# A change to a kernel

A Trainium2 kernel in raw Bass. Each change is traced through the code before it is run; then its result is given, and at the end why.

## The inputs

From the reference program:

~~~python
D_MODEL = 1024
BATCH = 1
SEQ = 256
DEPTH = 2
GRID_W = 64
CTX_LEN = 256
EPS = 1e-6
ROPE_BASE = 10000.0
F32 = jnp.float32
ML_HEADS = 4
ML_QK = 128
ML_V = 256
ML_CHUNK = 64
ML_QKW = ML_HEADS * ML_QK
ML_W = ML_HEADS * ML_V
SSD_HEADS = 16
SSD_P = 64
SSD_N = 64
SSD_GROUPS = 2
SSD_HPG = SSD_HEADS // SSD_GROUPS
SSD_CONV = 5
SSD_CHUNK = 64
SSD_W = SSD_HEADS * SSD_P
SSD_GN = SSD_GROUPS * SSD_N
SSD_XBC = SSD_W + 2 * SSD_GN
MLA_HEADS = 8
MLA_NOPE = 64
MLA_ROPE = 32
MLA_V = 64
MLA_Q_RANK = 384
MLA_KV_RANK = 256
MLA_SCALE = (MLA_NOPE + MLA_ROPE) ** -0.5
Q_BLOCK = 128
RW_HEADS = 16
RW_N = 64
RW_DECAY_RANK = 64
RW_A_RANK = 64
RW_GATE_RANK = 128
RW_W = RW_HEADS * RW_N
N_EXPERTS = 16
N_GROUPS = 4
EXPERTS_PER_GROUP = N_EXPERTS // N_GROUPS
TOP_K = 2
EXPERT_FF = 512
AB_SPLITS = (ML_QKW, ML_QKW, ML_W, ML_W, 2 * ML_HEADS, 2 * ML_HEADS, SSD_W, SSD_XBC, 2 * SSD_HEADS)
AB_IN = sum(AB_SPLITS)
AB_OUT = ML_W + SSD_W
MLA_IN = sum(MLA_SPLITS)
RW_IN = sum(RW_SPLITS)
~~~

The reference program's inputs, by name, type and shape:

~~~text
x: float32 [1, 256, 1024]
c: float32 [1, 1024]
ctx: float32 [1, 256, 1024]
c_ctx: float32 [1024]
w_mod: float32 [2, 1024, 6144]
b_mod: float32 [2, 6144]
norm_g: float32 [2, 4, 1024]
ab_w_in: float32 [1, 1024, 5424]
ab_w_out: float32 [1, 2048, 1024]
ml_i_bias: float32 [1, 2, 4]
ml_f_bias: float32 [1, 2, 4]
ml_norm: float32 [1, 1024]
ssd_conv_w: float32 [1, 5, 1280]
ssd_conv_b: float32 [1, 1280]
ssd_dt_bias: float32 [1, 2, 16]
ssd_a_log: float32 [1, 2, 16]
ssd_d: float32 [1, 16]
ssd_norm: float32 [1, 1024]
cd_w_in: float32 [1, 1024, 4128]
cd_w_out: float32 [1, 1536, 1024]
mla_qn: float32 [1, 384]
mla_w_uq: float32 [1, 384, 768]
mla_kvn: float32 [1, 256]
mla_w_ukv: float32 [1, 256, 1024]
rw_mu: float32 [1, 3456]
rw_w0: float32 [1, 2, 1024]
rw_w2: float32 [1, 2, 64, 1024]
rw_a0: float32 [1, 2, 1024]
rw_a2: float32 [1, 2, 64, 1024]
rw_g2: float32 [1, 128, 1024]
rw_kk: float32 [1, 1024]
rw_ka: float32 [1, 1024]
rw_rk: float32 [1, 16, 64]
rw_ln: float32 [1, 1024]
router_w: float32 [1024, 16]
router_bias: float32 [16]
exp_w_gate: float32 [2, 16, 1024, 512]
exp_w_up: float32 [2, 16, 1024, 512]
exp_w_down: float32 [2, 16, 512, 1024]
sh_w_gate: float32 [2, 1024, 512]
sh_w_up: float32 [2, 1024, 512]
sh_w_down: float32 [2, 512, 1024]
~~~

## The kernel

This version passes the check below. Parts that the changes do not touch are left out, as marked.

~~~python
from contextlib import ExitStack
import numpy as np
import concourse.bass as bass
from concourse import mybir
F32 = mybir.dt.float32
F32R = mybir.dt.float32r
ALU = mybir.AluOpType
ACT = mybir.ActivationFunctionType
AX = mybir.AxisListType
P = 128
D = 1024
KD = D // P
# ... lines 13 to 24 left out
L = 64
# ... lines 26 to 48 left out
def constants():
# ... lines 50 to 69 left out
    one = np.ones((P, 2, 8, L), np.float32)
    one[:, 0, :, 0] = 0
    one[:, 1, :, L - 1] = 0
    c["restart"] = one.reshape(P, 2, 8 * L)
# ... lines 74 to 81 left out
class Steps:
    def __init__(self, known):
        self.known, self.new, self.block = known, {}, 0
    def name(self, label):
        return label if label[0] == "let go" else (self.block, label)
# ... lines 87 to 99 left out
    def wait_ge(self, sem, value):
        if sem is not None and self.waited.get(id(sem), 0) < value:
            self.waited[id(sem)] = value
            self.e.wait_ge(sem, value)
def program(nc, A, out, known):
    steps = Steps(known)
    with ExitStack() as ctx:
# ... lines 107 to 111 left out
        dve_done, pool_done = semaphore("vector_steps_done"), semaphore("gpsimd_steps_done")
# ... lines 113 to 149 left out
        with nc.sbuf_tensor("arena", [P, 35000], F32) as arena:
# ... lines 151 to 206 left out
        for n_, c_ in (("rv", C_RV), ("r", C_R)):
# ... lines 208 to 220 left out
        def stream_weights(last):
            while issued[0] <= min(last + NSLOT, len(pieces) - 1):
                i = issued[0]
                if i >= NSLOT:
                    sp.wait_ge(*at(("let go", i - NSLOT)))
# ... lines 226 to 228 left out
        def let_go(key):
            return ("let go", piece_at[key])
# ... lines 231 to 281 left out
        def vadd(o, a, b):
            return nc.vector.tensor_tensor(o, a, b, ALU.add)
# ... lines 284 to 292 left out
        class Norm:
            def __init__(self, tag, n, cols, dim, at_, sums, spread, rooms=4):
# ... lines 295 to 297 left out
                self.sq = region(at_, rooms, T)
                self.root = region(at_ + rooms * T, P)[:, 0:cols // 4]
# ... lines 300 to 438 left out
        def add_bias(l, r0, r1, dst, o):
            b0 = VEC["b_mod"] + 48 * l
            bias = vec[:, b0 + r0:b0 + r1].unsqueeze(2).to_broadcast([P, r1 - r0, 2])
            dve.step(vadd(dst, o[:, 2 * r0:2 * r1].rearrange("p (m s) -> p m s", s=2), bias))
        def scale_of(l, a):
# ... lines 444 to 447 left out
            else:
                nc.vector.scalar_tensor_tensor(moda[:, a], x, 1.0, g, ALU.add, ALU.mult).then_inc(dve_done, dve.tick("moda"))
        def modulation():
# ... lines 451 to 470 left out
            def dve_():
# ... lines 472 to 479 left out
                for j in range(6):
                    k, s, c = shift_job(j)
                    nc.vector.tensor_scalar(a_u_plain[:, k, c], a_u_plain[:, k, c], moda[:, 0, k, s:s + 1], mod[:, k, s:s + 1],
                                            ALU.mult, ALU.add).then_inc(dve_done, dve.tick())
# ... lines 484 to 530 left out
        def residual_modulated(r, v, y, a, shift, dst, c0=0, beside=None, sp_=None):
# ... lines 532 to 547 left out
            def dve_():
                r.invert()
                r.spread_landed(dve)
                for k in range(KD):
# ... lines 552 to 555 left out
                    vadd(h[:, k, c0:T], h[:, k, c0:T], y[:, k, c0:T]).then_inc(dve_done, dve.tick(("h", k)))
# ... lines 557 to 684 left out
        def soft(x, tmp, out, sign, tag):
# ... lines 686 to 688 left out
            dve.step(v.tensor_scalar(tmp[2], tmp[1], 1.0, None, ALU.add), (tag, "1+e"))
            dve.step(v.tensor_scalar(tmp[0], tmp[2], -1.0, 1e-30, ALU.add, ALU.max))
# ... lines 691 to 695 left out
            dve.step(vadd(tmp[3], tmp[3], tmp[0]))
            dve.step(v.tensor_scalar(tmp[0], x, 0.0, None, ALU.max if sign > 0 else ALU.min))
            dve.step(nc.vector.tensor_tensor(out, tmp[0], tmp[3], ALU.add if sign > 0 else ALU.subtract))
# ... lines 699 to 703 left out
        def scans(src, dst_f, dst_b, op, first):
            n = src[0].shape[0]
            unit = (ones if op == ALU.add else zeros)[0:n, 0:1]
            how = (ALU.mult, ALU.add) if op == ALU.add else (ALU.add, ALU.max)
# ... lines 708 to 719 left out
        def project_rest():
# ... lines 721 to 726 left out
            def mlstm_rows():
                dve.step(nc.vector.memset(zeros[:], 0.0))
                dve.step(nc.vector.tensor_scalar(x, x, a_bias[0:8, 0:1], None, ALU.add))
                f = a_gates[0:8, 1, :]
                dve.step(nc.vector.tensor_scalar(f, f, a_bias[0:8, 1:2], None, ALU.add))
                soft(f, tmp, lf, -1, "lf")
                scans((lf, lf), bf, bb, ALU.add, 0.0)
# ... lines 734 to 737 left out
                for b, m, e in ((bf, mf, 0), (bb, mb, 1)):
                    dve.step(vadd(tmp[0], b, m))
                    dve.step(nc.vector.tensor_scalar(a_em[:, e], tmp[0], -87.0, None, ALU.max), ("m", e))
                dve.step(nc.vector.tensor_scalar(a_negm, a_negm, -1.0, None, ALU.mult))
            def ssd_rows():
                dve.step(nc.vector.tensor_scalar(raw, raw, a_bias[:, 2:3], None, ALU.add))
# ... lines 744 to 746 left out
                scans((la, la), a_brow[:, 0], a_brow[:, 1], ALU.add, 0.0)
                dve.step(nc.vector.tensor_copy(dt_rows, dt), "B rows")
            def convolution():
                for f in range(10):
# ... lines 751 to 753 left out
                    for t in range(CONV):
                        w = col("ssd_conv_w", 10 * t + f)
                        if t == 0:
                            dve.step(nc.vector.tensor_scalar(o, a_xbc[:, f, :, t:t + 256], w, col("ssd_conv_b", f), ALU.mult, ALU.add))
                        else:
                            dve.step(nc.vector.scalar_tensor_tensor(o, a_xbc[:, f, :, t:t + 256], w, o, ALU.mult, ALU.add), ("conv", f, t))
# ... lines 760 to 884 left out
        def mlstm():
# ... lines 886 to 932 left out
            def act_():
# ... lines 934 to 941 left out
                for it in range(n):
                    hd, d = head(it)
                    for i, t in enumerate(tile_order[d]):
                        if it + 1 < n:
                            exponentials_row(it + 1, i)
                        at_ = 4 * it + i
                        if d == 0:
                            act.wait_ge(*at(("inv", at_)))
                            nc.scalar.activation(token_tile(it, t), tile_bank(it, i)[:, 0:MLV], ACT.Copy, scale=head_inv[:, at_:at_ + 1]).then_inc(
                                act_done, act.tick(("tile out", at_)))
                        else:
                            act.wait_ge(*at(("tile out", at_)))
# ... lines 954 to 957 left out
            def dve_():
                def mask(it):
# ... lines 960 to 962 left out
                    vadd(ps[4], ps[3], a_mask[:, it % 2]).then_inc(dve_done, dve.tick(("masked", it)))
# ... lines 964 to 971 left out
                def finish_tile(it, i):
                    hd, d = head(it)
                    t, at_ = tile_order[d][i], 4 * it + i
                    dve.wait_ge(*at(("num", it, i)))
                    inv, den = head_inv[:, at_:at_ + 1], tile_bank(it, i)[:, MLV:MLV + 1]
                    dve.step(nc.vector.tensor_tensor(inv, c_em[:, d, t, d * MLH + hd:d * MLH + hd + 1], den, ALU.max))
                    dve.step(nc.vector.scalar_tensor_tensor(inv, den, -1.0, inv, ALU.mult, ALU.max))
                    dve.step(nc.vector.reciprocal(inv, inv), ("inv", at_))
                    if d == 1:
                        o = token_tile(it, t)
                        dve.wait_ge(*at(("tile out", 4 * (it - 1) + t)))
                        nc.vector.scalar_tensor_tensor(o, tile_bank(it, i)[:, 0:MLV], inv, o, ALU.mult, ALU.add).then_inc(
                            dve_done, dve.tick(("tile out", at_)))
# ... lines 985 to 1073 left out
        def ssd():
# ... lines 1075 to 1114 left out
            def dve_():
                def mask(it):
# ... lines 1117 to 1120 left out
                    vadd(masked[:, it % 2], ps[it % 4], a_mask[:, it % 2]).then_inc(dve_done, dve.tick(("masked", it)))
# ... lines 1122 to 1136 left out
            def read_pair(p):
                dve.wait_ge(*at(("y", 4 * p + 3)))
                x = xs(p, 0, T)
                dve.step(nc.vector.scalar_tensor_tensor(x, x, a_cols[:, 16 + p:17 + p], halves_of(ps[4 + p % 2]),
                                                        ALU.mult, ALU.add), ("y read", p))
# ... lines 1142 to 1288 left out
        def moe_block(l, c0, next_norm=None):
# ... lines 1290 to 1321 left out
            def sp_():
# ... lines 1323 to 1341 left out
                for k in range(2):
                    sp.wait_ge(*at(("let go", piece_at[("sh", l, k)])))
                load_half(2, 0, third)
                load_half(2, 1, third)
                sp.wait_ge(*at(("let go", piece_at[("sh", l, 2)])))
# ... lines 1347 to 1372 left out
            def pe_():
# ... lines 1374 to 1436 left out
                for t in range(nt if l == 0 else 0):
                    pe.wait_ge(*at(("y scaled", t)))
                    for k in range(KD):
                        at_ = 256 * (k % 2) + P * (t % 2)
                        m = nc.tensor.transpose(ps[4 * (t // 2) + k // 2][:, at_:at_ + P], m_ysh[:, t, k * P:(k + 1) * P], ident[:])
# ... lines 1442 to 1573 left out
            def rank_of(x, out, a, tag):
# ... lines 1575 to 1581 left out
                dve.step(vadd(g_, g_, e_))
                dve.step(v.tensor_reduce(out, g_, AX.X, ALU.add))
            def route_masks():
                v = nc.vector
                dve.wait_ge(*at("affinities"))
                dve.step(vadd(flat16[sel], flat16[aff], m_bias.unsqueeze(1).to_broadcast([P, nt, NE])))
# ... lines 1588 to 1592 left out
                dve.step(v.tensor_reduce(pair_sum, t16[late], AX.X, ALU.add))
# ... lines 1594 to 1597 left out
                dve.step(v.tensor_reduce(tiny[:, 2, :, 0:1], flat16[weight], AX.X, ALU.add))
                dve.step(v.reciprocal(tiny[:, 3, :, 0:1], tiny[:, 2, :, 0:1]))
                dve.step(vmul(flat16[gates], flat16[weight], tiny[:, 3, :, 0:1].to_broadcast([P, nt, NE])))
            def route_slots():
# ... lines 1602 to 1609 left out
                dve.step(v.tensor_reduce(more, over, AX.X, ALU.add))
                dve.step(v.tensor_tensor_scan(upto, ones[:, 0:NE], more, 0.0, ALU.mult, ALU.add))
                dve.step(vadd(upto, upto, number))
                dve.step(vsub(start, upto, more))
                dve.step(v.tensor_scalar(start, start, float(BLOCK), 1.0, ALU.mult, ALU.add))
                dve.step(v.tensor_tensor(flat16[late], pos, start.unsqueeze(1).to_broadcast([P, nt, NE]), ALU.add), "positions used")
# ... lines 1616 to 1618 left out
                dve.step(v.tensor_reduce(s, flat16[slot1], AX.X, ALU.add))
                dve.step(vsub(b, s, a))
                dve.step(v.tensor_scalar(slots[:, 0:nt, :], slot_rows, -1.0, None, ALU.add), "slots")
                used, expert, new = block_row[:, 0, :], block_row[:, 0, :], block_row[:, 1, :]
                dve.step(v.tensor_scalar(end, upto, 1.0, None, ALU.add))
# ... lines 1624 to 1626 left out
                dve.step(v.tensor_reduce(expert, by_block, AX.X, ALU.add))
# ... lines 1628 to 1631 left out
                for i, x in ((0, a), (1, b)):
                    dve.step(v.tensor_tensor(flat16[late], flat16[slot1], x.to_broadcast([P, nt, NE]), ALU.is_equal))
                    dve.step(vmul(flat16[late], flat16[late], flat16[gates]))
                    dve.step(v.tensor_reduce(slot_gates[:, 0:nt, i:i + 1], flat16[late], AX.X, ALU.add), "tables used")
            def dve_():
                one = nc.vector.scalar_tensor_tensor
# ... lines 1638 to 1667 left out
                for t in range(nt):
                    y = m_ysh[:, t, :]
                    dve.wait_ge(y_gathered[t], 32 * (l + 1) if t < 2 else 32)
                    for a in range(2):
                        dve.step(one(y, m_yg[:, t, a, :], slot_gates[:, t, a:a + 1], y, ALU.mult, ALU.add), ("y", t))
# ... lines 1673 to 1679 left out
                for s, c, ci in segments(c0):
                    dve.wait_ge(*at(("y turned", ci.stop // P - 1)))
                    for k in range(KD):
                        y = ps[4 * (ci.start // 256) + k // 2][:, 256 * (k % 2):256 * (k % 2) + 256]
                        one(h[:, k, c], y, moda[:, 3, k, s:s + 1], h[:, k, c], ALU.mult, ALU.add).then_inc(dve_done, dve.tick("h", ("h", s, k)))
# ... lines 1685 to 1687 left out
            def finish_rows():
                one, o = nc.vector.scalar_tensor_tensor, m_yg
                for half in range(2):
                    dve.wait_ge(*at(("gain", half)))
                for t in range(nt):
# ... lines 1693 to 1696 left out
                    for half in range(2):
                        c = slice(512 * half, 512 * half + 512)
                        one(o[:, t, 0, c], o[:, t, 0, c], roots[:, t:t + 1], m_htok[:, t, c], ALU.mult, ALU.add).then_inc(
# ... lines 1700 to 1746 left out
        def project_mla():
# ... lines 1748 to 1780 left out
            def dve_():
# ... lines 1782 to 1790 left out
                vadd(n_kr[r, 0, lat], n_kr[r, 0, lat], n_kr[r, 1, lat]).then_inc(dve_done, dve.tick())
# ... lines 1792 to 1816 left out
        def attention_heads():
# ... lines 1818 to 1836 left out
            def dve_():
                one = nc.vector.scalar_tensor_tensor
                for hd in range(AH):
# ... lines 1840 to 1842 left out
                    one(t, o[r, 0:NL], ASCALE, b_rope[r, 0, :], ALU.mult, ALU.mult).then_inc(dve_done, dve.tick())
                    dve.step(one(n_qh[r, hd, :], o[r2, 0:NL], ASCALE, b_rope[r2, 1, :], ALU.mult, ALU.mult), ("q read", hd))
                    vadd(n_qh[r, hd, :], n_qh[r, hd, :], t).then_inc(dve_done, dve.tick())
# ... lines 1846 to 1932 left out
        def project_rwkv():
# ... lines 1934 to 2022 left out
            def dve_():
                for i, x in enumerate(("rw_w0", "rw_a0")):
                    nc.vector.tensor_scalar(half_bias[:, i], vec[:, VEC[x]:VEC[x] + 16], 0.5, None, ALU.mult).then_inc(dve_done, dve.tick())
                nc.vector.tensor_scalar(ka1, vec[:, VEC["rw_ka"]:VEC["rw_ka"] + 8], -0.5, 1.0, ALU.mult, ALU.add).then_inc(dve_done, dve.tick())
                nc.vector.tensor_scalar(ka_half, vec[:, VEC["rw_ka"]:VEC["rw_ka"] + 8], 0.5, None, ALU.mult).then_inc(dve_done, dve.tick())
                dve.wait_ge(*at("pads"))
                for j, (_, _, dst, m) in enumerate(jobs):
# ... lines 2030 to 2033 left out
                    one = nc.vector.scalar_tensor_tensor
                    dve.step(vadd(t, x[:, :, 0:256], x[:, :, 2:258]))
                    dve.step(one(t, t, 0.5, x[:, :, 1:257], ALU.mult, ALU.subtract))
                    dve.step(one(o, t, col("rw_mu", m), x[:, :, 1:257], ALU.mult, ALU.add), ("mixed", j))
# ... lines 2038 to 2042 left out
                    if 0 <= k < 4 if j < 19 else 4 <= k < KD:
                        dve.wait_ge(*at(("kspread", k)))
                        one(b_kk[:, k, :], b_k[:, k, :], col("rw_kk", k), ps[3 + k % 4], ALU.mult, ALU.mult).then_inc(dve_done, dve.tick(("kn", k)))
# ... lines 2046 to 2062 left out
        def staging(d):
# ... lines 2064 to 2067 left out
            s = {n_: at(i) for i, n_ in enumerate(
                ("a0", "a1", "r0", "r1", "vt", "Ot", "RB", "RK", "D", "Dt", "D2", "D2t", "T", "S", "A", "t", "Pinv", "AK", "bt", "kt"))}
            s["W"] = (scratch[:] if d == 0 else arena[:, 0:512]).rearrange("p (h t) -> p h t", t=L)
            s.update(b=s["A"], k=s["t"], T1=s["T"], T2=s["T"], T4=s["T"], T8=s["T"], K2t=s["W"])
            s.update(D4=s["D"], D4t=s["Dt"], K4t=s["D2"], D8t=s["D2t"], N=s["D"], KN=s["Dt"], Nt=s["D2"], N2=s["Ot"],
                     V1=s["D2t"], V2=s["D2"], U=s["D2"])
# ... lines 2074 to 2077 left out
        natural = ("a", "b", "k", "r", "S", "Y", "z", "za", "D4", "D4t", "K4t", "T2", "N", "KN", "Nt", "V1")
        banks_taken, bank_user = [0], [{}, {}]
        rounds = []
        def rwkv_round(n, main, front):
            seg, i = main or (None, None)
            next_seg, j = front or (None, None)
            now = [dict(s, a=s[f"a{n % 2}"], r=s[f"r{n % 2}"], end=s[f"end{n % 2}"], sw=s[f"a{1 - n % 2}"], G=s[f"r{1 - n % 2}"],
# ... lines 2085 to 2087 left out
            def at_(label):
                return at((n,) + label)
            def at_last(label):
                return at((n - 1,) + label)
            def view(d, n_):
                return ps[4 * d + bank_no[n_]].rearrange("p (h t) -> p h t", t=L)
# ... lines 2094 to 2101 left out
            def take(n_, *users):
                bank_no[n_] = banks_taken[0] % 4
                banks_taken[0] += 1
                for d in range(2):
                    for m, user in bank_user[d].get(bank_no[n_], ()):
                        pe.wait_ge(*at((m, user + " read", d)))
                    bank_user[d][bank_no[n_]] = tuple((n, u) for u in users or (n_,))
            def ready(d, *labels):
                for label in labels:
                    pe.wait_ge(*at_((label, d)))
            def from_last(d, *labels):
                for label in labels:
                    pe.wait_ge(*at_last((label, d)))
            four = (0, 0), (1, 1), (0, 1), (1, 0)
            def head(n_, a, b, d, p, hf, start, stop):
                rows = half(d, hf, a)
                assert rows == half(d, hf, b)
                return nc.tensor.matmul(view(d, n_)[half(d, hf, n_), p, :], now[d][a][rows, p, :], now[d][b][rows, p, :], start=start, stop=stop)
            def both(n_, *pairs):
                for p in range(8):
                    for q, (a, b) in enumerate(pairs):
                        for d, hf in four:
                            m = head(n_, a, b, d, p, hf, q == 0, q == len(pairs) - 1)
                m.then_inc(pe_done, pe.tick((n, n_ + " product", 0), (n, n_ + " product", 1)))
            def opening(n_, a, b):
                for p in range(8):
                    for d, hf in four:
                        m = head(n_, a, b, d, p, hf, p == 0, False)
                m.then_inc(pe_done, pe.tick((n, n_ + " opened")))
            def adding(n_, *pairs):
                pe.wait_ge(*at_((n_ + " opened",)))
                for p in range(8):
                    for q, (a, b) in enumerate(pairs):
                        for d, hf in four:
                            m = head(n_, a, b, d, p, hf, False, p == 7 and q == len(pairs) - 1)
                m.then_inc(pe_done, pe.tick((n, n_ + " product", 0), (n, n_ + " product", 1)))
            def each(n_, a, b, d):
                for p in range(8):
                    for hf in range(2):
                        m = head(n_, a, b, d, p, hf, True, True)
                m.then_inc(pe_done, pe.tick((n, n_ + " product", d)))
            def turned(n_, x):
                for p in range(8):
                    for d, hf in four:
                        rows = slice(64 * hf, 64 * hf + 64)
                        m = nc.tensor.matmul(view(d, n_)[half(d, hf, n_), p, :], x[d][rows, p, :], ident[rows, rows], start=True, stop=True)
                m.then_inc(pe_done, pe.tick((n, n_ + " product", 0), (n, n_ + " product", 1)))
            def low_rank(n_, w, x):
                for p in range(8):
                    for d, hf in four:
                        rows, c = slice(64 * d, 64 * d + 64), first_column(next_seg, j, d)
                        m = nc.tensor.matmul(view(d, n_)[64 * hf:64 * hf + 64, p, :], w[rows, p * P + 64 * hf:p * P + 64 * hf + 64],
                                             x[rows, c:c + L], start=True, stop=True)
                m.then_inc(pe_done, pe.tick((n, n_ + " product", 0), (n, n_ + " product", 1)))
            def pe_decay():
                take("z")
                low_rank("z", b_w2, b_tw)
            def pe_first():
                take("X", "D")
                for d in range(2):
                    from_last(d, "a", "b")
                both("X", ("b", "a"))
            def pe_second():
                take("Xt", "Ot")
                both("Xt", ("a", "b"))
            def pe_round():
                following = rounds[n + 1] if front else None
                if not main:
                    pe_decay()
                if main:
                    take("AK")
                    for d in range(2):
                        from_last(d, "k")
                    both("AK", ("k", "a"))
                    if seg == 1:
                        take("RK")
                        for d in range(2):
                            from_last(d, "r")
                        both("RK", ("k", "r"))
                    take("D2")
# ... lines 2182 to 2188 stand in the diff
                        take("RB")
                        both("RB", ("b", "r"))
                    take("D4")
# ... lines 2192 to 2198 stand in the diff
                        ready(d, "K2t", "T1")
                    both("T2", ("K2t", "T1"))
                    take("bt")
                    turned("bt", [s["b"] for s in st])
                    take("kt")
                    turned("kt", [s["k"] for s in st])
                if front:
                    take("za")
                    low_rank("za", b_a2, b_al)
                if main:
                    take("D8t")
                    for d in range(2):
                        ready(d, "D4", "D4t")
                    both("D8t", ("D4", "D4t"))
                    take("T4")
                    for d in range(2):
                        ready(d, "K4t", "T2")
                    both("T4", ("K4t", "T2"))
                    take("vt")
                    turned("vt", [chunk(b_v, seg, i, d) for d in range(2)])
                    take("T8")
                    for d in range(2):
                        ready(d, "D8t", "T4")
                        each("T8", "D8t", "T4", d)
                    take("W")
# ... lines 2224 to 2230 stand in the diff
                    for d in range(2):
                        from_last(d, "S")
                    adding("W", ("a", "S"))
                    take("Nt")
                    both("Nt", ("T8", "Ot"))
                    take("V1")
                    for d in range(2):
                        ready(d, "W")
                    both("V1", ("T8", "W"))
                if front:
                    following["pe first"]()
                if main:
                    take("N2")
                    for d in range(2):
                        ready(d, "N", "Nt")
                    both("N2", ("Nt", "N"))
                    take("V2")
                    for d in range(2):
                        ready(d, "KN", "V1")
                    both("V2", ("KN", "V1"))
                if front:
                    following["pe second"]()
                if seg == 1:
                    take("Y")
                    opening("Y", "S", "r")
                if main:
                    take("U")
                    for d in range(2):
                        ready(d, "N2", "V2")
                        each("U", "N2", "V2", d)
                    if front and following["front"]:
                        following["pe decay"]()
                    for d in range(2):
                        ready(d, "U", "bt", "kt", "RB", "RK")
                    if seg == 1:
                        adding("Y", ("U", "RB"), ("vt", "RK"))
                    take("S")
                    both("S", ("bt", "U"), ("kt", "vt"))
                elif following["front"]:
                    following["pe decay"]()
            def act_round():
                def fn(d, label, o, x, f=ACT.Copy, **kw):
                    nc.scalar.activation(o, x, f, **kw).then_inc(act_done, act.tick((n, label, d)))
                def copied(n_, ds=(0, 1)):
                    for d in ds:
                        act.wait_ge(*at_((n_ + " product", d)))
                        nc.scalar.activation(now[d][n_], view(d, n_), ACT.Copy).then_inc(act_done, act.tick((n, n_, d), (n, n_ + " read", d)))
                def squashed(n_, d, dst, i):
                    act.wait_ge(*at_((n_ + " product", d)))
                    for p in range(8):
                        m = nc.scalar.activation(now[d][dst][:, p, :], view(d, n_)[:, p, :], ACT.Tanh, scale=0.5,
                                                 bias=half_bias[:, i, 8 * d + p:8 * d + p + 1])
                    m.then_inc(act_done, act.tick((n, n_ + " read", d), (n, "tanh " + n_, d)))
                def decays(d):
                    s = now[d]
                    act.wait_ge(*at_(("G-sw", d)))
                    fn(d, "next end", s["next_end"], s["G"][:, :, (L - 1) * (1 - d)], ACT.Exp, scale=-LWC)
                    fn(d, "Pinv", s["Pinv"], s["G"], ACT.Exp, scale=LWC)
                    fn(d, "Pexc", s["Pexc"], s["Pexc"], ACT.Exp, scale=-LWC)
                    if next_seg == 1:
                        act.wait_ge(*at_(("next end", d)))
                        fn(d, "Pinc", s["Pinc"], s["G"], ACT.Exp, scale=-LWC)
                if front:
                    for d in range(2):
                        squashed("z", d, "sw", 0)
                        act.wait_ge(*at_(("tanh z", d)))
                        fn(d, "sw", now[d]["sw"], now[d]["sw"], scale=0.5, bias=0.5)
                if main:
                    copied("D2")
                    copied("D2t")
                    for d in range(2):
                        act.wait_ge(*at_(("T1", d)))
                    copied("D4")
                    copied("D4t")
                    copied("T2", (0,))
                if front:
                    decays(0)
                    decays(1)
                if main:
                    copied("bt")
                    copied("kt")
                if front:
                    for d in range(2):
                        squashed("za", d, "A", 1)
                if main:
                    copied("D8t")
                    copied("T4", (0,))
                    copied("vt")
                    copied("N")
                    copied("W", (0,))
                    copied("Nt")
                    copied("V1", (0,))
                    copied("N2")
                    copied("V2", (0,))
            def go(ins, d, *names):
                dve.step(ins, *[(n, n_, d) for n_ in names])
            def mask(d, k):
                return b_rmask[:, d, k, :].unsqueeze(1).to_broadcast([P, 8, L])
            def masked(n_, source, d, k, *names):
                dve.wait_ge(*at_((source + " product", d)))
                go(vmul(now[d][n_], view(d, source), mask(d, k)), d, n_, *names)
            one_of_heads = stackid[:].unsqueeze(1).to_broadcast([P, 8, L])
# ... lines 2333 to 2338 stand in the diff
                    dve.wait_ge(*at_last(("V2 product", d)))
                    masked("Dt", "Xt", d, 4)
                for d in range(2):
                    go(vadd(now[d]["T1"], now[d]["D"], one_of_heads), d, "T1")
            def dve_third():
                for d in range(2):
                    dve.wait_ge(*at_last(("U product", d)))
                    masked("Ot", "Xt", d, 5, "Ot read")
            def dve_round():
                v = nc.vector
                following = rounds[n + 1] if front else None
                def scan_decay(d):
                    s = now[d]
                    dve.wait_ge(*at_(("sw", d)))
                    flat = [x.rearrange("p h t -> p (h t)") for x in (s["G"], b_restart[:, d].rearrange(
                        "p (h t) -> p h t", t=L), s["sw"])]
                    if d:
# ... lines 2356 to 2365 stand in the diff
                def sum_of(n_, x, d):
                    dve.wait_ge(*at_((x, d)))
                    dve.wait_ge(*at_((n_ + " product", d)))
                    go(vadd(now[d][n_], now[d][x], view(d, n_)), d, n_, n_ + " read")
                if main:
                    for d in range(2):
# ... lines 2372 to 2378 stand in the diff
                if main:
# ... lines 2380 to 2386 stand in the diff
                        s = now[d]
                        dve.wait_ge(*at_(("Pexc", d)))
                        go(v.scalar_tensor_tensor(s["next_a"], s["Pexc"], -2.0, chunk(b_kk, next_seg, j, d), ALU.mult, ALU.mult), d, "a")
                        if next_seg == 1:
                            dve.wait_ge(*at_(("Pinc", d)))
                            go(vmul(s["next_r"], s["Pinc"], chunk(b_r, 1, j, d, NC_)), d, "r")
                if main:
# ... lines 2394 to 2400 stand in the diff
                        s = now[d]
                        dve.wait_ge(*at_(("A ka", d)))
                        go(v.scalar_tensor_tensor(s["A"], s["A"], 1.0, s["Pinv"], ALU.add, ALU.mult), d, "A Pinv")
                if main:
                    copied("V1")
                if front:
                    following["dve first"]()
                if main:
                    copied("V2")
                if front:
                    for d in range(2):
                        s = now[d]
                        dve.wait_ge(*at_(("t k", d)))
                        go(vmul(s["k"], s["t"], s["Pinv"]), d, "k")
                    following["dve second"]()
                if main:
                    for d in range(2):
                        sum_of("U", "V2", d)
                if front:
                    following["dve third"]()
                if seg == 1:
                    for d in range(2):
                        dve.wait_ge(*at_(("Y product", d)))
                        y = chunk(b_y, 1, i, d, NC_)
                        go(vadd(y, y, view(d, "Y")), d, "Y read")
                if main:
                    for d in range(2):
                        s = now[d]
                        end = s["end"].unsqueeze(2).to_broadcast([P, 8, L])
                        dve.wait_ge(*at_(("S product", d)))
                        dve.wait_ge(*at_last(("next end", d)))
                        go(vadd(s["S"], s["S"], view(d, "S")), d, "S read")
                        go(vmul(s["S"], s["S"], end), d, "S")
            def pool_round():
                def go(ins, d, label):
                    pool.step(ins, (n, label, d))
# ... lines 2437 to 2451 stand in the diff
            return {"front": front, "pe": pe_round, "act": act_round, "dve": dve_round, "pool": pool_round, "pe decay": pe_decay,
                    "pe first": pe_first, "pe second": pe_second, "dve first": dve_first, "dve second": dve_second, "dve third": dve_third}
        def rwkv_chunks():
            chunks = [(seg, j) for seg in range(2) for j in range(NC_ // L)]
            for n in range(len(chunks) + 1):
                rounds.append(rwkv_round(n, chunks[n - 1] if n else None, chunks[n] if n < len(chunks) else None))
            def pe_():
                for one in rounds:
                    one["pe"]()
            def act_():
                for one in rounds:
                    one["act"]()
            def dve_():
# ... lines 2465 to 2471 stand in the diff
        ka_half = region(34592, 8)
        half_bias = region(34600, 2, 16)
        def rwkv_out():
            asum, bonus, sq = (region(24064 + 2048 * i, KD, NL) for i in range(3))
            root, pick = region(30208, NL, rows=16), region(30464, 30)
            def pe_():
                pe.wait_ge(*at("pick"))
                for f in range(KD):
                    pe.wait_ge(*at(("y square", f)))
                    nc.tensor.matmul(ps[7][0:16, 0:NL], pick[:, 14 - 2 * f:30 - 2 * f], sq[:, f, :], start=f == 0,
                                     stop=f == KD - 1).then_inc(pe_done, pe.tick("y sums"))
                for f in range(KD):
                    for d in range(2):
                        j, r = 2 * f + d, slice(64 * d, 64 * d + 64)
                        pe.wait_ge(*at(("rate", j - 6)))
                        mms(ps[j % 6][:, 0:NL], [(b_a2[r, f * P:(f + 1) * P], b_al[r, lat])]).then_inc(pe_done, pe.tick(("rates", j)))
                pe.wait_ge(*at("y inv"))
                pe.wait_ge(loads_landed, loads[0] + 16)
                for f in range(KD):
                    pe.wait_ge(*at(("rk sum operand", f)))
                    pe.wait_ge(*at(("normed", f - 3)))
                    pe.wait_ge(*at(("rate", 15)))
                    o = ps[f % 3]
                    nc.tensor.matmul(o[:, 0:NL], blockones[:], asum[:, f, :], start=True, stop=True)
                    spread_heads(o[:, NL:T], f, root).then_inc(pe_done, pe.tick(("ro", f)))
                    pe.wait_ge(*at(("gated", f - 3)))
                    mms(ps[3 + f % 3][:, 0:NL], [(b_g2[:, f * P:(f + 1) * P], b_gl)]).then_inc(pe_done, pe.tick(("gate", f)))
            def act_():
                for f in range(KD):
                    nc.scalar.activation(sq[:, f, :], b_y[:, f, :], ACT.Square).then_inc(act_done, act.tick(("y square", f)))
                act.wait_ge(*at("y sums"))
                nc.scalar.activation(root, ps[7][0:16, 0:NL], ACT.Sqrt, bias=epsc[0:16, :], scale=1.0 / RN).then_inc(act_done, act.tick("y root"))
                for f in range(KD):
                    for d in range(2):
                        j = 2 * f + d
                        act.wait_ge(*at(("rates", j)))
                        nc.scalar.activation((asum, bonus)[d][:, f, :], ps[j % 6][:, 0:NL], ACT.Sigmoid,
                                                      bias=col("rw_a0", 8 * d + f)).then_inc(act_done, act.tick(("rate", j)))
            def dve_():
                one = nc.vector.scalar_tensor_tensor
                dve.step(nc.vector.tensor_scalar(ka2, ka1, 4.0, -2.0, ALU.mult, ALU.add))
                dve.wait_ge(*at("y root"))
                dve.step(nc.vector.reciprocal(root, root), "y inv")
                for f in range(KD):
                    a = asum[:, f, :]
                    dve.wait_ge(*at(("rate", 2 * f + 1)))
                    dve.step(vadd(a, a, bonus[:, f, :]))
                    dve.step(nc.vector.tensor_scalar(a, a, col("rw_ka", f), ka2[:, f:f + 1], ALU.mult, ALU.add))
                    dve.step(vmul(a, a, b_k[:, f, lat]))
                    dve.step(one(a, a, col("rw_rk", f), b_r[:, f, :], ALU.mult, ALU.mult), ("rk sum operand", f))
                for f in range(KD):
                    dve.wait_ge(*at(("ro", f)))
                    dve.step(vmul(bonus[:, f, :], b_v[:, f, lat], ps[f % 3][:, 0:NL]))
                    dve.step(one(b_y[:, f, :], b_y[:, f, :], col("rw_ln", f), ps[f % 3][:, NL:T], ALU.mult, ALU.mult), ("normed", f))
                    dve.step(vadd(b_y[:, f, :], b_y[:, f, :], bonus[:, f, :]))
                    dve.wait_ge(*at(("gate", f)))
                    vmul(b_y[:, f, :], b_y[:, f, :], ps[3 + f % 3][:, 0:NL]).then_inc(dve_done, dve.tick(("gated", f)))
            def pool_():
                make_pick(pick)
            def sp_():
                load(nc.sync, b_g2, A["rw_g2"].rearrange("l r n -> (l r) n"))
                stream_weights(piece_at[("r", 1)])
            block(pe_, act_, dve_, pool_, sp_)
        ka2 = region(34592, 8)
        load_all()
        modulation()
        project_gates()
        project_rest()
        mlstm()
        mlstm_out()
        ssd_prepare()
        ssd()
        ssd_norm()
        a_y = region(9216, KD, T)
        norm_y = Norm("y", KD, T, D, 13312, 0, 4, rooms=2)
        out_projection(0, a_oz, 16, 0, a_y, PARTS + 16384, norm_y)
        residual_modulated(norm_y, Norm("v", KD, T, D, 14520, 5, 6), a_y, 1, 24, m_v, 0,
                           Beside([9, 10, 11], 1, [(36, 48, mod[:, 36:48])]), router_tables)
        norm_u1 = Norm("u", 2 * KD, T, D, 0, 0, 4)
        moe_block(0, 0, norm_u1)
# ... lines 2552 to 2584 left out
~~~

## The check

Each version is built for the chip and then run in the instruction-level simulator with its race detector on. The run must end, and the outputs must be finite and agree with the reference within bounds. A version can fail by a data race, a semaphore race, a deadlock, NaN or inf, wrong values, a read of memory that it has not written, or a refusal by the build. The simulator fills memory that was never written with NaN and refuses most reads of bytes that still belong to an earlier tile.

## Change 1, to the kernel above

~~~diff
--- before.py
+++ after.py
@@ -2182,7 +2182,7 @@
                     for d in range(2):
                         ready(d, "D", "Dt")
                         each("D2", "Dt", "D", d)
-                    take("D2t", "D2t", "K2t")
+                    take("D2t")
                     for d in range(2):
                         each("D2t", "D", "Dt", d)
                     if seg == 1:
@@ -2192,7 +2192,7 @@
                     for d in range(2):
                         ready(d, "D2", "D2t")
                     both("D4", ("D2t", "D2"))
-                    take("D4t", "D4t", "K4t")
+                    take("D4t")
                     both("D4t", ("D2", "D2t"))
                     take("T2")
                     for d in range(2):
@@ -2224,7 +2224,7 @@
                     for d in range(2):
                         ready(d, "AK", "vt")
                     opening("W", "AK", "vt")
-                    take("N", "N", "KN")
+                    take("N")
                     for d in range(2):
                         ready(d, "T8", "Ot")
                     both("N", ("Ot", "T8"))
@@ -2333,6 +2333,7 @@
             def dve_first():
                 for d in range(2):
                     dve.wait_ge(*at_last(("N2 product", d)))
+                    dve.wait_ge(*at_last(("KN", d)))
                     masked("D", "X", d, 2, "D read")
             def dve_second():
                 for d in range(2):
@@ -2356,10 +2357,6 @@
                         flat = [x[:, ::-1] for x in flat]
                     go(v.tensor_tensor_scan(flat[0], flat[1], flat[2], 0.0, ALU.mult, ALU.add), d, "G")
                     go(vsub(s["Pexc"], s["G"], s["sw"]), d, "G-sw")
-                def with_one(n_, source):
-                    for d in range(2):
-                        dve.wait_ge(*at_((source, d)))
-                        go(vadd(now[d][n_], view(d, source), one_of_heads), d, n_, n_ + " read")
                 def copied(n_, d=1):
                     dve.wait_ge(*at_((n_ + " product", d)))
                     go(v.tensor_copy(now[d][n_], view(d, n_)), d, n_, n_ + " read")
@@ -2372,7 +2369,6 @@
                         masked("AK", "AK", d, 0, "AK read")
                         if seg == 1:
                             masked("RK", "RK", d, 1, "RK read")
-                    with_one("K2t", "D2t")
                 if front:
                     for d in range(2):
                         scan_decay(d)
@@ -2380,7 +2376,6 @@
                     if seg == 1:
                         for d in range(2):
                             masked("RB", "RB", d, 1, "RB read")
-                    with_one("K4t", "D4t")
                     copied("T2")
                 if front:
                     for d in range(2):
@@ -2394,7 +2389,6 @@
                     copied("T4")
                     for d in range(2):
                         sum_of("T8", "T4", d)
-                    with_one("KN", "N")
                     copied("W")
                 if front:
                     for d in range(2):
@@ -2437,15 +2431,26 @@
                 def across(x):
                     return x.unsqueeze(2).to_broadcast([P, 8, L])
                 g = nc.gpsimd.tensor_tensor
-                for d in range(2):
+                def with_one(n_, source):
+                    for d in range(2):
+                        pool.wait_ge(*at_((source, d)))
+                        if n_ == "K4t":
+                            pool.wait_ge(*at_(("D4t product", d)))
+                        go(g(now[d][n_], now[d][source], one_of_heads, ALU.add), d, n_)
+                if main:
+                    with_one("K2t", "D2t")
+                    with_one("K4t", "D4t")
+                for d in range(2 if front else 0):
                     s = now[d]
                     pool.wait_ge(*at_(("tanh za", d)))
                     go(g(s["t"], s["A"], across(ka_half), ALU.mult), d, "A ka")
-                for d in range(2):
+                for d in range(2 if front else 0):
                     s = now[d]
                     pool.wait_ge(*at_(("A Pinv", d)))
                     go(g(s["b"], s["A"], chunk(b_kk, next_seg, j, d), ALU.mult), d, "b")
-                for d in range(2):
+                if main:
+                    with_one("KN", "N")
+                for d in range(2 if front else 0):
                     t = now[d]["t"]
                     go(g(t, t, across(ka1), ALU.add), d, "t")
                     go(g(t, t, chunk(b_k, next_seg, j, d), ALU.mult), d, "t k")
@@ -2465,7 +2470,7 @@
                 for one in rounds:
                     one["dve"]()
             def pool_():
-                for one in rounds[:-1]:
+                for one in rounds:
                     one["pool"]()
             block(pe_, act_, dve_, pool_)
         ka1 = region(34584, 8)
~~~

### Trace

1. The diff in order.
 - Three `take` calls (`D2t`, `D4t`, `N`) drop their second reader label, which affects PSUM bank bookkeeping.
 - `dve_first` gains a wait on last round's `KN`.
 - DVE loses `with_one` and its three calls for `K2t`, `K4t` and `KN`. These read PSUM and wrote W, D2 and Dt.
 - `pool_round` gains `with_one`, which reads the SBUF copies and writes the same destinations. The old Pool loops become conditional on `front`.
 - `pool_` now runs every round, the last included.

2. Aliases from `staging`: `K2t=s["W"]`, `D4=D`, `D4t=Dt`, `K4t=D2`, `D8t=D2t`, `N=D`, `KN=Dt`, `Nt=D2`, `N2=Ot`, `V1=D2t`, `V2=U=D2`. Each moved add therefore has a source buffer and a destination buffer that other names reuse within the same round.

3. Bank bookkeeping. Does any engine still read the D2t, D4t or N bank without a label? Pool now reads `now[d][source]`, which is SBUF, so GpSimd touches no PSUM; the Trainium skill's PSUM page forbids it that. The remaining reader is ACT's `copied`, which ticks `(n, n_ + " read", d)` for d 0 and 1. A later `take` of that bank waits for exactly this label, so dropping the second user matches the reads that are left.

4. Operand legality of `g(now[d][n_], now[d][source], one_of_heads, ALU.add)`. Output and first input are [P, 8, L]. `one_of_heads` is `stackid[:].unsqueeze(1).to_broadcast([P, 8, L])`, the same view DVE already adds to `D` in SBUF. Pool already writes staging buffers `b` and `t`. Half layouts: `natural` holds D4t and K4t both, N and KN both, and D2t and K2t neither. Each source therefore matches its destination's layout, and the stacked identity is added at the right rows.

5. K2t, rounds 1 to last.
 - Pool waits `at_(("D2t", d))`, ticked by ACT's copy, so the source bytes are written.
 - Destination W: its last reader is `both("V1", ("T8", "W"))` of round n-1. The D2t product is a later TensorE matmul, the Trainium skill says matmuls complete in program order, and ACT waited for that product. The overwrite is ordered.
 - Consumer: `ready(d, "K2t", "T1")` before T2.
 - Next writer of W: ACT and DVE `copied("W")` after the W product, which is behind T2.
 - Next writer of source D2t: D8t's copy, after the D8t product. That product is issued after PE has waited for K2t of both directions.

6. K4t.
 - Pool waits `("D4t", d)` and also `("D4t product", d)`.
 - The destination is D2, read by the D4 and D4t products; both are complete at that wait.
 - The source is Dt, filled by ACT's D4t copy.
 - Consumer: `ready(d, "K4t", "T2")` before T4.
 - D2 is next overwritten by `copied("Nt")`, whose product follows T4.
 - The source Dt is next overwritten by KN, which is on Pool after this read and on the same partitions, hence the same Q7 core. KN also waits for N, whose product follows T4, which waited for K4t. The read is finished before the write by that chain alone.

7. KN.
 - Pool waits `("N", d)`. It reads D and writes Dt.
 - Dt still holds D4t for the D8t product. That is earlier on PE than the N product that ACT's N copy waited for, so it is closed.
 - Consumer: `ready(d, "KN", "V1")` before V2.
 - Is the read of D protected from the next round? The next writer is `masked("D", "X", d, 2, ...)` in `dve_first`. The N2 product alone says nothing about Pool's read. The added line `dve.wait_ge(*at_last(("KN", d)))` covers it.
 - Dt is next written in `dve_second`, behind `("V2 product", d)`, and V2 read KN.

8. The new wait in the first round: `following["dve first"]` called from round 0 belongs to round 1, so `at_last` names round 0's KN, which never exists. The neighbouring wait on round 0's N2 product is in the same position. `wait_ge` does nothing when `sem is not None` fails; the body of `at` is left out, but both names take the same path through it.

9. Can the new Pool order deadlock? Take a middle round, n=4.
 - Pool: K2t, K4t, "A ka", "b", KN, "t", "t k".
 - K2t needs ACT's D2t; K4t needs ACT's D4t. ACT reaches these after squashing z and after T1, which DVE issued in the previous round. T2 then gets K2t, and ACT's `copied("T2", (0,))` and DVE's `copied("T2")` go on.
 - "A ka" needs `tanh za`, which ACT does after bt and kt; neither needs a later Pool step.
 - "b" needs "A Pinv" from DVE, issued after `copied("W")`. W needs vt, AK and last round's S, not KN.
 - KN needs N, whose product needs T8 from DVE's `sum_of("T8", "T4", d)`. T4 needed K4t, which is earlier on Pool.
 - DVE then does `copied("V1")`, which needs T8 and W only, then `dve_first` waits for KN. Pool reaches KN with b already released by "A Pinv", which DVE issued earlier. No cycle.
 - PE: `pe first` waits for a and b, before V2 waits for KN. Pool supplies b first, then KN. "t k" comes after KN, and DVE asks for it only after `copied("V2")`.

10. First and last rounds. In round 0 `main` is None, so no `with_one` runs and only front loops do. In the last round `front` is None: `range(2 if front else 0)` is empty, so `next_seg`, `j` and `following` are not touched by Pool. The three adds still run there because `rounds[:-1]` became `rounds`. Without that, T2 would lack K2t; with it, K2t, K4t and KN are ticked.

11. Names and labels. Pool's local `go(ins, d, label)` takes three arguments and `with_one` passes three; it ticks `(n, "K2t", d)`, the form `ready` looks up. No printed DVE call to `with_one` remains. Pool steps increment one engine's semaphore in queue order. The inside of `pool.step` is left out, but no new Pool operand depends on the preceding Pool step's output.

12. Values. K2t was PSUM plus identity; now it is ACT's SBUF copy plus identity. If staging is a rounded type this adds one small rounding before a matmul that takes such operands anyway. The printed lines do not show that type, and the effect should be small.

13. Weighing. No access was found without an order, and no wait without a source. The riskiest new access is Pool's read of N in buffer D against the next round's mask into D; `dve.wait_ge(*at_last(("KN", d)))` closes it. The remaining doubt lies in left-out parts: the step helper and staging dtypes. The forecast is a pass.

Verdict before the run: it passes the check (chance of passing: 88 in 100).

### Result

The version passed the check. It also gave the right result on a Trainium2 chip.

## Why change 1 passed

A near version failed with a data race:

~~~text
RaceCondition: Single-core race (core 0)
WRITE(arena) without proper synchronization with prior op READ(arena) which is Pool instruction #154, but this WRITE is only synchronized with Pool instructions through #153.
Prior Instruction I-22988 :  PL TensorTensor wait:S[scalar_steps_done]>=860 out=[dt.float32@arena_set+28672:[[35000, 128], [1, 512]]] in=[dt.float32@arena_set+28160:[[35000, 128], [1, 512]], dt.float32@stackid_set:[[64, 128], [0, 8], [1, 64]]] op=AluOpType.add  update:S[gpsimd_steps_done]++1
[cut]
~~~

From that version to this one:

~~~diff
--- before.py
+++ after.py
@@ -2334,4 +2334,5 @@
                 for d in range(2):
                     dve.wait_ge(*at_last(("N2 product", d)))
+                    dve.wait_ge(*at_last(("KN", d)))
                     masked("D", "X", d, 2, "D read")
             def dve_second():
~~~

The adds moved from DVE to Pool, and the `KN` add now reads the SBUF copy of `N` in place of its PSUM bank; that copy aliases `D` (`N=s["D"]`, `KN=s["Dt"]`). The riskiest place is the next DVE write of `D`: `masked("D", "X", d, 2, "D read")` in `dve_first`. While DVE did the `KN` add itself, it read the PSUM view of `N` and did not read `D` at all. The read of `D` is new and stands on Pool, so only a wait can order it. The `N2 product` wait cannot, because N2 reads `N` and `Nt`, not `KN`, and PE waits for `KN` only after it. V2 does read `KN`, but the mask into `D` comes before the V2 wait in `dve_second`.

`dve.wait_ge(*at_last(("KN", d)))` closes this. The near version differs by that line alone. Its message reports an arena WRITE synchronized with Pool only through #153, while Pool #154, an add with `stackid`, reads arena+28160 and writes +28672, 512 columns on. That fits `KN` reading `D` and writing `Dt`. The writing instruction is cut off, so the mask into `D` is the likely partner. The deciding rule comes from the code's aliases and the message.

The other adds are held by consumers on PE: `ready(d, "K2t", "T1")` and `ready(d, "K4t", "T2")`.

The trace in hindsight. The forecast was right. Step 7 decided it: it asked who protects Pool's read of `D`, showed that the N2 product does not, and named the added wait; the near version's race bears that out.

Step 9 is partly false: ACT "reaches these after squashing z and after T1" holds for D4t only. `copied("D2t")` stands before ACT's wait for `T1`. The absence of a cycle is unaffected.

Steps 8, 11 and 12 rested on left-out lines: the body of `at`, `pool.step` and the staging dtype. The pass settles the first-round wait. The message shows `dt.float32` for this add's arena input and output, so step 12's conditional rounding finds no support there.

To carry over. When an operation moves to another engine, list the next writer of every buffer it reads as well as of the one it writes, through all aliases and into the next round. A wait on a product that does not consume the moved operation's result, and that PE issued before it had waited for that result or for anything that follows it, does not order its read.
